# A change to a kernel

A Trainium2 kernel in raw Bass. Each change is traced through the code before it is run; then its result is given, and at the end why.

## The inputs

From the reference program:

~~~python
D_MODEL = 1024
BATCH = 1
SEQ = 512
DEPTH = 1
CHUNK = 64
Q_BLOCK = 128
SB_HEADS = 8
SB_HD = 64
SB_DIM = SB_HEADS * SB_HD
ML_HEADS = 4
ML_HD = 128
ML_DIM = ML_HEADS * ML_HD
CONV_W = 4
MEM_LEN = 256
MEM_HEADS = 4
MEM_HD = 128
MEM_DIM = MEM_HEADS * MEM_HD
N_BRANCH = 3
N_KEYS = 128
N_EXPERTS = N_KEYS * N_KEYS
PEER_HEADS = 8
PEER_QDIM = 256
PEER_HALF = PEER_QDIM // 2
PEER_TOPK = 16
PEER_BLOCK = 128
EPS = 1e-6
IN_COLS = 3 * SB_DIM + 3 * ML_DIM + 2 * ML_HEADS + ML_DIM + MEM_DIM + N_BRANCH * D_MODEL
kernel_name = "hybrid_stickbreak_mlstm_memxattn_peer"
_drawn_inputs = setup_inputs
def setup_inputs(seed: int = 0) -> dict:
    key = jax.random.key(seed)
    ks = jax.random.split(key, 26)
    def nrm(k, shape, scale):
        return jax.random.normal(k, shape, jnp.float32) * scale
    L = DEPTH
    return {
        "x": nrm(ks[0], (BATCH, SEQ, D_MODEL), 1.0),
        "mem": nrm(ks[1], (BATCH, MEM_LEN, D_MODEL), 1.0),
        "g_mix": 1.0 + nrm(ks[2], (L, D_MODEL), 0.1),
        "w_in": nrm(ks[3], (L, D_MODEL, IN_COLS), D_MODEL ** -0.5),
        "b_igate": nrm(ks[4], (L, ML_HEADS), 0.1),
        "b_fgate": 3.0 + nrm(ks[5], (L, ML_HEADS), 0.5),
        "conv_w": nrm(ks[6], (L, CONV_W, 2 * ML_DIM), 0.5),
        "conv_b": nrm(ks[7], (L, 2 * ML_DIM), 0.02),
        "ml_norm_g": 1.0 + nrm(ks[8], (L, ML_HD), 0.1),
        "mem_norm_g": 1.0 + nrm(ks[9], (L, D_MODEL), 0.1),
        "w_mem_kv": nrm(ks[10], (L, D_MODEL, 2 * MEM_DIM), D_MODEL ** -0.5),
        "q_norm_g": 1.0 + nrm(ks[11], (L, MEM_HD), 0.1),
        "k_norm_g": 1.0 + nrm(ks[12], (L, MEM_HD), 0.1),
        "w_sb_o": nrm(ks[13], (L, SB_DIM, D_MODEL), SB_DIM ** -0.5),
        "w_ml_o": nrm(ks[14], (L, ML_DIM, D_MODEL), ML_DIM ** -0.5),
        "w_mem_o": nrm(ks[15], (L, MEM_DIM, D_MODEL), MEM_DIM ** -0.5),
        "b_gate": nrm(ks[16], (L, N_BRANCH * D_MODEL), 0.1),
        "w_out": nrm(ks[17], (L, D_MODEL, D_MODEL), D_MODEL ** -0.5),
        "g_ffn": 1.0 + nrm(ks[18], (L, D_MODEL), 0.1),
        "w_peer_q": nrm(ks[19], (L, D_MODEL, PEER_HEADS * PEER_QDIM), D_MODEL ** -0.5),
        "peer_k1": nrm(ks[20], (L, PEER_HEADS, N_KEYS, PEER_HALF), PEER_HALF ** -0.5),
        "peer_k2": nrm(ks[21], (L, PEER_HEADS, N_KEYS, PEER_HALF), PEER_HALF ** -0.5),
        "peer_u": nrm(ks[22], (L, N_EXPERTS, D_MODEL), D_MODEL ** -0.5),
        "peer_v": nrm(ks[23], (L, N_EXPERTS, D_MODEL), 0.5),
    }
def setup_inputs(seed=0):
    import zlib
    import numpy as np
    out = dict(_drawn_inputs(seed))
    spreads = {}
    factors = {'b_igate': 64.0, 'conv_b': 3.348, 'q_norm_g': 3.16, 'k_norm_g': 3.259}
    for name, (base, spread) in spreads.items():
        noise = np.random.default_rng([zlib.crc32(name.encode()), seed]).standard_normal(out[name].shape)
        drawn = base * np.exp(spread * noise) if base else spread * noise
        out[name] = __import__('jax').numpy.asarray(drawn.astype(out[name].dtype))
    for name, factor in factors.items():
        out[name] = (out[name] * factor).astype(out[name].dtype)
    return out
~~~

## The kernel

This version passes the check below. Parts that the changes do not touch are left out, as marked.

~~~python
from contextlib import ExitStack
import concourse.bass as bass
import numpy as np
from concourse import mybir
F32 = mybir.dt.float32
F32R = mybir.dt.float32r
BF16 = mybir.dt.bfloat16
U32 = mybir.dt.uint32
ALU = mybir.AluOpType
ACT = mybir.ActivationFunctionType
AX = mybir.AxisListType
P = 128
T = 512
TT = T // P
D = 1024
KD = D // P
MEM = 256
MT = MEM // P
SBH, SBD = 8, 64
MLH = 4
NH = 4
HD = 128
BANK = 512
CAUSAL_AT = [0, 512, 1024, 896]
# ... lines 25 to 30 left out
NEG = -3.0e38
GT = 8
PAIR = 2
# ... lines 34 to 39 stand in the diff
N_GATE = N_TOP + PER_BLOCK * (NBLK // 4)
PAIRS = SBH // 2
MASKED = -1.0e30
EARLY = (N_GATE + 8, N_GATE + 12, N_GATE + 16)
SPREAD = 128.0
KEEP = 1.0 - 1.0 / SPREAD
I_T, I_IF, I_N, I_KV, I_G, I_BR, I_OUT, I_PQ = 0, 16, 17, 33, 41, 65, 77, 85
ITEMS = 101
# ... lines 48 to 54 stand in the diff
    if n in KV_AT:
        n = I_KV + KV_AT.index(n)
    elif I_KV <= n < I_G + GATES_IN_KV:
        n = I_G + (n - I_KV - 2) // 3
    return n + 1 if n > I_IF else n
EXP_AFTER, TURN_AFTER = (10, 20, 31, 44), (20, 33, 45, 52)
C_MIX, C_MEM, C_FFN, C_BGATE, C_CONVW, C_CONVB, C_MLG, C_QG, C_KG, NCOLS = 0, 8, 16, 24, 48, 80, 88, 89, 90, 91
def at_least(eng, sem, value):
    if isinstance(value, int) and value <= 0:
        return
    eng.wait_ge(sem, value)
def build(nc, A, out, gates_dram, pre_dram, acts_dram):
    ctx = ExitStack()
    with ctx:
        def sb(name, cols, dt=F32, rows=P):
            return ctx.enter_context(nc.sbuf_tensor(name, [rows, cols], dt))
        def sem(name):
            return ctx.enter_context(nc.semaphore(name))
        ident = sb("ident", P)
# ... lines 74 to 76 left out
        eps_col = sb("eps_col", 1)
# ... lines 78 to 81 left out
        roots = sb("roots", 64)
# ... lines 83 to 87 left out
        def carve(name, at, size, dt=F32):
# ... lines 89 to 99 left out
        w_raw = carve("w_raw", 14336, 4096)
# ... lines 101 to 127 left out
        pre_stage = carve("pre_stage", 5120, 1024)
# ... lines 129 to 166 left out
        xr4 = parts(xT_r, KD, T)
# ... lines 168 to 173 left out
        raw3 = w_raw.rearrange("p (s c) -> p s c", c=D)
        wr4 = w_r.rearrange("p (s w c) -> p s w c", s=2, w=2)
# ... lines 176 to 200 left out
        r_abs, r_f, r_lf, r_b, r_a, r_max, r_m, r_zero = (row(n) for n in range(8))
# ... lines 202 to 236 left out
        ps = ctx.enter_context(nc.psum_tensor("ps", [P, 8 * BANK], F32))
        def bank(b, n=1):
# ... lines 239 to 244 stand in the diff
        squared, rooted, scaled = sem("squared"), sem("rooted"), sem("scaled")
        turned, xT_hi, xT_out, memT_hi, memT_out = (
            sem("turned"), sem("xT_hi"), sem("xT_out"), sem("memT_hi"), sem("memT_out"))
# ... lines 248 to 254 stand in the diff
        pre_stored = [sem(f"pre_stored{s}") for s in range(2)]
        pre_back = [sem(f"pre_back{s}") for s in range(4)]
        y_hi, y_lo, m_hi, m_lo = sem("y_hi"), sem("y_lo"), sem("m_hi"), sem("m_lo")
        if_ln = sem("if_ln")
        rows_made, thr_made, cols_turned, cols_out = sem("rows_made"), sem("thr_made"), sem("cols_turned"), sem("cols_out")
# ... lines 260 to 287 left out
        u_hi, u_done, gelu_done = sem("u_hi"), sem("u_done"), sem("gelu_done")
        u_lo, u_lo_dve = sem("u_lo"), sem("u_lo_dve")
# ... lines 290 to 296 stand in the diff
                eng.wait_ge(w_lo_dve, made_by_dve + 1)
            elif not isinstance(n, int) or n >= 0:
                eng.wait_ge(w_lo_ready, n + (1 - made_by_dve))
        def wait_low_u(eng, n):
            if isinstance(n, int) and n < N_TOP:
                at_least(eng, u_lo, n + 1)
            else:
                eng.wait_ge(u_lo_dve, n - (N_TOP - 1))
        block = ctx.enter_context(nc.Block())
        @block.gpsimd
        def _(pool):
            pool.memset(ident[:, :], 0.0).then_inc(const_set, 1)
            pool.memset(neg_tri[:, :], -1.0).then_inc(const_set, 1)
            pool.memset(neg_ones[:, :], -1.0).then_inc(const_set, 1)
            pool.memset(eps_col[:, :], EPS).then_inc(const_set, 1)
# ... lines 312 to 322 left out
            def keep_causal(buf, done):
# ... lines 324 to 327 left out
                ins.then_inc(done, 1)
            def low_ws(base, count):
# ... lines 330 to 336 stand in the diff
                    with pool.Fori(0, count // 4) as o:
# ... lines 338 to 344 stand in the diff
            for h in range(MLH):
                pool.wait_ge(e_ready, h + 1)
                keep_causal(ew[h], e_masked)
            low_ws(I_G + 18, I_PQ + 1 - I_G - 18)
            pool.wait_ge(h_normed, 2 * TT)
            low_ws(I_PQ + 1, ITEMS - I_PQ - 1)
            pool.wait_ge(w_lo_ready, ITEMS - len(DVE_LOW))
            pool.iota(iota3, pattern=[[1, NKEYS], [0, PAIR]], base=0, channel_multiplier=0,
                      allow_small_or_imprecise_dtypes=True).then_inc(const_made, 1)
            for n in range(N_TOP):
                pool.wait_ge(u_hi, n + 1)
                pool.tensor_tensor(u2[n % 4][:, 1, :], u_raw[n % 4], u2[n % 4][:, 0, :].bitcast(F32),
                                   ALU.subtract).then_inc(u_lo, 1)
        @block.sync
# ... lines 359 to 365 stand in the diff
            load_item(0, 0)
            sp.dma_start(cols[:, :], A["cols"]).then_inc(params_in, 16)
            sp.dma_start(bif[:, :], A["bif"]).then_inc(params_in, 16)
            for s in range(1, 4):
                load_item(s, s)
# ... lines 371 to 384 stand in the diff
            for m in range(24):
                while loaded <= gate_at(m) + 4:
                    load_item(loaded, loaded % 4)
# ... lines 388 to 392 left out
                sp.wait_ge(pre_out, m + 1)
                sp.dma_start(pre_dram[m // 2, :, (m % 2) * T:(m % 2 + 1) * T],
                             pre_stage[:, (m % 2) * T:(m % 2 + 1) * T]).then_inc(pre_stored[m % 2], 16)
# ... lines 396 to 433 left out
            sp.wait_ge(item_done, I_OUT)
            for n in range(2):
                load_u(n, n)
            sp.wait_ge(hT_done, KD)
# ... lines 438 to 488 left out
            with sp.Fori(1, NCH // 2 - 1) as j:
# ... lines 490 to 500 left out
            sp.wait_ge(stored, 16 * (TT + 1))
        @block.tensor
# ... lines 503 to 511 stand in the diff
                        pe.wait_ge(landed, k + 1)
                    for ww, wa in PARTS:
                        ins = pe.matmul(bank(b), wr4[:, s, ww, k * P:(k + 1) * P], act[:, wa, k, :],
                                        start=k == 0 and ww + wa == 0, stop=k == KD - 1 and ww == 1)
                ins.then_inc(item_done, 1)
            def n_item(n, s, j, b0, act, tiles, landed=None):
                take_item(n)
                for k in range(2):
                    if landed is not None:
                        pe.wait_ge(landed, (2 * j + k) // 2 + 1)
                    for t in range(tiles):
                        for ww, wa in PARTS:
                            ins = pe.matmul(bank(b0 + t), act[:, wa, 2 * j + k, t * P:(t + 1) * P],
                                            wr4[:, s, ww, k * BANK:(k + 1) * BANK],
                                            start=j == 0 and k == 0 and ww + wa == 0,
                                            stop=j == 3 and k == 1 and ww == 1, skip_group_check=True)
# ... lines 528 to 533 stand in the diff
                    ins = turn(bank(k)[:, i * P:(i + 1) * P], xs3[:, i, k * P:(k + 1) * P])
                    if i == TT - 1:
                        ins.then_inc(turned, 1)
            for n in range(4):
                t_item(n, n % 2, n, xr4, landed=xT_out if n == 0 else None)
            pe.wait_ge(scaled, TT + MT)
            for k in range(KD):
                for i in range(MT):
                    ins = turn(bank(4 + k // 2)[:, (k % 2 * MT + i) * P:(k % 2 * MT + i + 1) * P],
                               mems3[:, i, k * P:(k + 1) * P])
                ins.then_inc(turned, 1)
            with pe.Fori(1, I_IF // 4) as i:
                for s in range(4):
# ... lines 547 to 553 stand in the diff
                elif b == 1:
                    pe.wait_ge(proj_out, I_IF)
                    pe.wait_ge(rows_made, 1)
                elif b >= 2:
                    pe.wait_ge(n_out, (b - 1) * TT)
                for j in range(4):
                    n = I_N + 4 * b + j
# ... lines 561 to 569 stand in the diff
                for j in range(4):
                    n = KV_AT[4 * b + j]
                    n_item(n, n % 2, j, (4, 2)[b], mr4, MT)
# ... lines 573 to 577 left out
            def turn_rows():
                pe.wait_ge(thr_made, 1)
                pe.wait_ge(y_out, PAIRS - 1)
                for i, r in enumerate((r_a, r_m)):
                    for t in range(TT):
                        at = (i * TT + t) * 4
                        ins = turn(bank(6)[:, at:at + 4], r[:, t * P:(t + 1) * P], 4)
                ins.then_inc(cols_turned, 1)
            def causal(s, kt, q0=None):
                q0 = kt if q0 is None else q0
                at = s * 3 * BANK + CAUSAL_AT[kt] + (q0 - kt) * P
# ... lines 589 to 605 left out
            def sb_suffix(h):
                for w, made in enumerate((keep_hi, keep_lo)):
                    pe.wait_ge(made, h + 1)
                    for kt in range(TT):
                        upto = TT if h < 2 else min(kt + 2, TT)
                        for k2 in range(kt, upto):
                            behind = rest_r if h >= 2 and kt else ones_r
# ... lines 613 to 646 left out
            def ml_values(h):
                pe.wait_ge(w_ready, h + 1)
                for t in range(TT):
                    at = (h % 2 * 3 + t // 2) * BANK + (t % 2) * (HD + 1)
# ... lines 651 to 662 left out
            pe.wait_ge(num_out, MLH)
# ... lines 664 to 674 left out
            def mem_scores(h):
                at_least(pe, mexp_ready, h - 1)
                for t in range(TT):
                    at = (h % 2) * 2 * BANK + t * MEM
# ... lines 679 to 711 left out
            def branch(b):
                pe.wait_ge(y_lo, b + 1)
                for i in range(4):
                    n, b0 = I_BR + i, 2 * i
                    take_item(b * 4 + n, len(DVE_LOW))
                    if isinstance(b, int) and b == 0:
                        pe.wait_ge(*((mlT_out, 2), (mlT_out, MLH), (mpT_out, NH), (my_out, NH))[i])
                    else:
                        pe.wait_ge(br_used, b * 8 + (2 * i - 6))
                    for e in range(2):
                        for k in range(4):
                            for ww, wa in PARTS:
                                at = (wa * 4 + k) * T
# ... lines 725 to 807 left out
            pe.wait_ge(x2_made, KD)
# ... lines 809 to 812 left out
            def gate_group(g, s):
                pe.wait_ge(oh_ready, g + 1)
                at_least(pe, gate_out, g if s % 4 == 0 else g - 2)
                for q in range(GT):
                    for w in range(2):
                        at = (2 + 2 * (s % 4 % 3)) * BANK + q * P
# ... lines 819 to 840 left out
            def landed(s):
# ... lines 842 to 860 left out
        def _(act):
            steps = [0]
            def link(ins):
                steps[0] += 1
                ins.then_inc(act_step, 1)
                act.wait_ge(act_step, steps[0])
# ... lines 867 to 872 left out
            for dst, src in ((tri_r, neg_tri[:, :]), (ones_r, neg_ones[:, :]), (ident_bf, ident[:, :]), (mask_bf, mask)):
                act.activation(dst, src, ACT.Copy).then_inc(sb_consts, 1)
            def root_x(i):
                act.activation(roots[:, i:i + 1], sums[:, i:i + 1], ACT.Sqrt, bias=eps_col[:, :],
                               scale=1.0 / D).then_inc(rooted, 1)
# ... lines 878 to 887 left out
            def mem_norm():
# ... lines 889 to 891 left out
                act.activation(roots[:, TT:S_Q], sums[:, TT:S_Q], ACT.Sqrt, bias=eps_col[:, :],
                               scale=1.0 / D).then_inc(rooted, 1)
            def high_w(n, q):
                act.wait_ge(w_in[q], (n // 4 + 1) * 16 if isinstance(n, int) else n * 4 + (16 - 4 * q))
# ... lines 896 to 902 stand in the diff
                act.activation(xr4[:, 0, k, :], bank(k), ACT.Copy,
                               scale=cols[:, C_MIX + k:C_MIX + k + 1]).then_inc(xT_hi, 1)
            for n in range(4):
                act.wait_ge(item_done, n + 1)
                act.activation(projT3[:, n, :], bank(n), ACT.Copy, scale=SBD ** -0.5).then_inc(proj_out, 1)
                high_w(n + 2, (n + 2) % 4)
                if n == 0:
                    mem_norm()
            def project(i, last=False):
                for s in range(4):
                    act.wait_ge(item_done, i * 4 + (s + 1))
                    act.activation(projT[:, bass.ds((i * 4 + s) * T, T)], bank(s), ACT.Copy).then_inc(proj_out, 1)
                    if last and s == 2:
                        act.wait_ge(if_in, 16)
                        act.wait_ge(w_in[I_IF % 4], (I_IF // 4 + 1) * 16)
                        link(act.activation(raw3[:, I_IF % 4, :].rearrange("p (k c) -> p k c", c=P)[:, :, 32:32 + MLH],
                                            wf_raw.rearrange("p (k c) -> p k c", c=MLH), ACT.Copy))
                    high_w(i * 4 + (s + 2), (s + 2) % 4)
            with act.Fori(1, I_IF // 4 - 1) as i:
                project(i)
# ... lines 923 to 937 stand in the diff
                        act.activation(projT3[:, 8 + g, :], conv_out[:, g % 2, :], ACT.Silu).then_inc(silu_done, 1)
            for n in range(I_KV + 2, gate_at(2) + 4):
                high_w(n, n % 4)
            act.wait_ge(qk_squared, 2)
            act.activation(roots[:, S_Q:S_ML], sums[:, S_Q:S_ML], ACT.Sqrt, bias=eps_col[:, :],
                           scale=1.0 / HD).then_inc(qk_rooted, 1)
            high_w(I_G + 4, (I_G + 4) % 4)
            high_w(I_G + 5, (I_G + 5) % 4)
            def region(s):
                return ps[:, s * 3 * BANK:s * 3 * BANK + CAUSAL]
            def ln_pair(p):
                act.wait_ge(z_ready, p + 1)
                for h in range(2):
                    step(act.activation(lk[h], region(h), ACT.Abs))
# ... lines 952 to 960 stand in the diff
            def hi_part(h):
                act.wait_ge(*((keep_ready, h + 1) if h < 2 else (keep_summed, h - 1)))
                act.activation(lkr[0][h % 2], lk[h % 2], ACT.Copy).then_inc(keep_hi, 1)
            def exp_part(h):
                act.wait_ge(suffix_done, h + 1)
                at_least(act, y_done, h // 2)
                act.activation(aw[h % 2], region(h % 2), ACT.Exp).then_inc(a_ready, 1)
# ... lines 968 to 973 stand in the diff
                hi_part(2 * p)
                hi_part(2 * p + 1)
                high_ws(n, n + 1)
# ... lines 977 to 982 stand in the diff
            high_ws(I_G + 18, I_G + 19)
            act.activation(ml_o, ml_o, ACT.Sigmoid).then_inc(sig_o, 1)
            high_ws(I_G + 20, I_G + 21)
            act.wait_ge(ml_squared, 1)
            act.activation(roots[:, S_ML:S_H], sums[:, S_ML:S_H], ACT.Sqrt, bias=eps_col[:, :],
                           scale=1.0 / HD).then_inc(ml_rooted, 1)
            high_ws(I_G + 22)
            act.wait_ge(qk_normed, 1)
            for h in range(NH):
                act.wait_ge(qkT_done, h + 1)
                act.activation(mem_qT3[:, h, :], bank(h), ACT.Copy, scale=qg_scaled[:, 0:1]).then_inc(qkT_out, 1)
            act.wait_ge(qkT_done, NH + 1)
            act.activation(mem_kT, bank(4, 2), ACT.Copy, scale=cols[:, C_KG:C_KG + 1]).then_inc(qkT_out, 1)
            act.wait_ge(y_out, PAIRS)
            act.activation(y_r[:, 0:2048], y_sbT, ACT.Copy).then_inc(y_hi, 1)
            high_ws(I_G + 23)
            def mem_exp(h):
                act.wait_ge(mmax_ready, h + 1)
                at_least(act, mpT_done, h - 1)
                for t in range(TT):
                    at = (h % 2) * 2 * BANK + t * MEM
# ... lines 1004 to 1010 left out
            for h in range(NH):
                act.wait_ge(mpT_done, h + 1)
                at_least(act, my_done, h - 1)
                act.activation(probsT[:, h % 2, :, :], bank(4, 2).rearrange("p (m t) -> p m t", t=T),
                               ACT.Copy).then_inc(mpT_out, 1)
# ... lines 1016 to 1019 left out
            for h in range(MLH):
                act.wait_ge(mlT_done, h + 1)
                act.activation(yT[1][:, h, :], bank(h), ACT.Copy, scale=cols[:, C_MLG:C_MLG + 1]).then_inc(mlT_out, 1)
            act.wait_ge(mlT_out, MLH)
            act.activation(y_r[:, 4096:6144], y_mlT, ACT.Copy).then_inc(y_hi, 1)
            act.wait_ge(my_out, NH)
            act.wait_ge(y_lo, 2)
            act.activation(y_r[:, 8192:10240], y_memT, ACT.Copy).then_inc(y_hi, 1)
# ... lines 1028 to 1030 left out
            def merged_hi(q):
                act.wait_ge(gated, 10 + 2 * q)
                act.activation(merged_r[:, q * D:(q + 1) * D], mergedT[:, q * D:(q + 1) * D], ACT.Copy).then_inc(m_hi, 1)
# ... lines 1034 to 1055 left out
            for t in range(TT):
                c_ = slice(S_H + t, S_H + t + 1)
                link(square_h(1, t))
                act.activation(roots[:, c_], sums[:, c_], ACT.Sqrt, bias=sums[:, S_H + 8 + t:S_H + 9 + t],
                               scale=1.0 / D).then_inc(h_rooted, 1)
            high_w(I_PQ + 1, (I_PQ + 1) % 4)
            for k in range(KD):
                act.wait_ge(hT_done, k + 1)
                g_ = cols[:, C_FFN + k:C_FFN + k + 1]
                act.activation(hr4[:, 0, k, :], bank(k), ACT.Copy, scale=g_).then_inc(hT_hi, 1)
            def score_copy(g, s):
                act.wait_ge(score_done, g + 1)
                at_least(act, score_used, g - 1)
                act.activation(sc3[:, s % 2, :], bank(4 + s % 2), ACT.Copy).then_inc(score_out, 1)
            def high_u(n, s):
                act.wait_ge(u_in[s], (n - s) * 4 + 16 if isinstance(n, int) else n * 4 + (16 - 4 * s))
                at_least(act, u_done, n - 3)
                act.activation(u2[s][:, 0, :], u_raw[s], ACT.Copy, scale=KEEP).then_inc(u_hi, 1)
            def queries(i, last=False):
                for s in range(4):
                    act.wait_ge(item_done, i * 4 + (I_PQ + s + 1))
                    at_least(act, score_done, i * 4 + (s - 3))
                    act.activation(qryT3[:, s, :], bank(s), ACT.Copy).then_inc(pq_out, 1)
# ... lines 1079 to 1093 left out
            act.wait_ge(item_done, ITEMS)
            high_u(1, 1)
            score_copy(15, 15)
            def gate_exp(t):
                act.wait_ge(cand_top, t + 1)
                act.activation(lists[t % 2].gate, lists[t % 2].gate, ACT.Exp).then_inc(cand_exp, 1)
# ... lines 1100 to 1106 left out
            def gate_copy(g, i):
                act.wait_ge(gate_done, g + 1)
                act.activation(stage4[:, i // 4 % 2, :, (i % 4) * GT:(i % 4 + 1) * GT],
                               bank(2 + 2 * (i % 4 % 3), 2).rearrange("p (q k) -> p k q", k=NKEYS),
                               ACT.Copy).then_inc(gate_out, 1)
# ... lines 1112 to 1129 left out
            def prepare(n, s):
                act.wait_ge(v_in[s], (n - s) * 4 + 16 if isinstance(n, int) else n * 4 + (16 - 4 * s))
                at_least(act, down_done, n - 3)
                act.activation(v2[s][:, 0, :], vr[:, s, :], ACT.Copy, scale=KEEP).then_inc(v_hi, 1)
                act.wait_ge(w_full, n + 1)
                act.activation(w2[:, s, 0, :], wf[:, s % 2, :], ACT.Copy, scale=1.0 / SPREAD).then_inc(w_hi, 1)
# ... lines 1136 to 1145 left out
            with act.Fori(1, NCH) as c:
# ... lines 1147 to 1149 left out
        def _(dve):
            steps = [0]
            def link(ins):
                steps[0] += 1
                ins.then_inc(dve_step, 1)
                dve.wait_ge(dve_step, steps[0])
            dve.wait_ge(const_made, 4)
            dve.tensor_tensor(rest_r, neg_ones[:, :], neg_tri[:, :], ALU.subtract).then_inc(rest_made, 1)
# ... lines 1158 to 1167 stand in the diff
                dve.wait_ge(xT_hi, k + 1)
                dve.scalar_tensor_tensor(out=xr4[:, 1, k, :], in0=bank(k), scalar=cols[:, C_MIX + k:C_MIX + k + 1],
                                         in1=xr4[:, 0, k, :].bitcast(F32), op0=ALU.mult,
                                         op1=ALU.subtract).then_inc(xT_out, 1)
            dve.wait_ge(rooted, TT + 1)
            link(dve.reciprocal(rstd[:, TT:S_Q], roots[:, TT:S_Q]))
# ... lines 1174 to 1176 left out
            for k in range(KD):
                g_ = cols[:, C_MEM + k:C_MEM + k + 1]
                dve.wait_ge(turned, KD + k // 2 * 2 + 2)
# ... lines 1180 to 1182 left out
                dve.scalar_tensor_tensor(out=mr4[:, 1, k, :], in0=src, scalar=g_,
                                         in1=mr4[:, 0, k, :].bitcast(F32), op0=ALU.mult,
                                         op1=ALU.subtract).then_inc(memT_out, 1)
            def conv(g):
                dve.wait_ge(proj_out, 8 + g + 1)
                at_least(dve, silu_done, g - 1)
                x_, y_ = projT3[:, 8 + g, :], conv_out[:, g % 2, :]
                w = [cols[:, C_CONVW + g * 4 + k:C_CONVW + g * 4 + k + 1] for k in range(4)]
                link(dve.tensor_scalar(y_, x_, w[3], cols[:, C_CONVB + g:C_CONVB + g + 1], ALU.mult, ALU.add))
                for k in range(3):
                    lag = 3 - k
                    ins = dve.scalar_tensor_tensor(out=y_[:, lag:T], in0=x_[:, 0:T - lag], scalar=w[k],
                                                   in1=y_[:, lag:T], op0=ALU.mult, op1=ALU.add)
# ... lines 1196 to 1201 stand in the diff
            link(dve.tensor_tensor(r_lf, r_f, r_abs, ALU.subtract))
# ... lines 1203 to 1214 stand in the diff
                conv(2 * b + 1)
                dve.wait_ge(item_done, I_N + 4 * b + 4)
                for t in range(TT):
# ... lines 1218 to 1223 left out
                    if b == 3 and t == 1:
                        low_w(I_KV + 1)
            low_w(I_KV + 2)
            dve.wait_ge(n_out, 4 * TT)
            link(dve.tensor_tensor(qk_squares[:, 0:2048], mem_q, mem_q, ALU.mult))
            dve.tensor_reduce(sums[:, S_Q:S_K], qk_squares[:, 0:2048].rearrange("p (g c) -> p g c", c=HD), AX.X,
                              ALU.add).then_inc(qk_squared, 1)
# ... lines 1231 to 1237 stand in the diff
                dst = mem_k3 if t < MT else mem_v3
                dve.tensor_copy(dst[:, t % MT, :], bank((4, 2)[t // MT] + t % MT)).then_inc(n_out, 1)
            take_gate(0)
            low_w(I_KV + 4)
            low_w(I_KV + 5)
# ... lines 1243 to 1246 left out
            dve.tensor_reduce(sums[:, S_K:S_ML], qk_squares[:, 2048:3072].rearrange("p (g c) -> p g c", c=HD), AX.X,
                              ALU.add).then_inc(qk_squared, 1)
            take_gate(1)
            low_w(I_KV + 7)
# ... lines 1251 to 1267 left out
            def keep(h):
                dve.wait_ge(ln_ready, h + 1)
                dve.scalar_tensor_tensor(out=lk[h % 2], in0=region(h % 2), scalar=0.0, in1=lk[h % 2],
                                         op0=ALU.max, op1=ALU.add).then_inc(keep_ready, 1)
# ... lines 1272 to 1274 left out
                for k in (2, 1):
                    at = CAUSAL_AT[k] + P
# ... lines 1277 to 1281 left out
            def low_part(h):
                dve.wait_ge(keep_hi, h + 1)
                dve.tensor_tensor(lkr[1][h % 2], lk[h % 2], lkr[0][h % 2].bitcast(F32), ALU.subtract).then_inc(keep_lo, 1)
# ... lines 1285 to 1322 left out
            def divide(h):
# ... lines 1324 to 1331 left out
                for t in range(TT):
                    at = (h % 2 * 3 + t // 2) * BANK + (t % 2) * (HD + 1)
# ... lines 1334 to 1343 left out
            dve.wait_ge(num_out, MLH)
            link(dve.tensor_tensor(squares, y_ml, y_ml, ALU.mult))
            dve.tensor_reduce(sums[:, S_ML:S_H], squares.rearrange("p (g c) -> p g c", c=HD), AX.X,
                              ALU.add).then_inc(ml_squared, 1)
# ... lines 1348 to 1369 left out
            dve.tensor_tensor(y_r[:, 2048:4096], y_sbT, y_r[:, 0:2048].bitcast(F32), ALU.subtract).then_inc(y_lo, 1)
# ... lines 1371 to 1382 left out
            for b in (1, 2):
                dve.wait_ge(y_hi, b + 1)
                dve.tensor_tensor(y_r[:, b * 4096 + 2048:(b + 1) * 4096], (y_sbT, y_mlT, y_memT)[b],
                                  y_r[:, b * 4096:b * 4096 + 2048].bitcast(F32), ALU.subtract).then_inc(y_lo, 1)
# ... lines 1387 to 1400 left out
            def merged_lo(q):
                dve.wait_ge(m_hi, q + 1)
                dve.tensor_tensor(merged_r[:, 4096 + q * D:4096 + (q + 1) * D], mergedT[:, q * D:(q + 1) * D],
                                  merged_r[:, q * D:(q + 1) * D].bitcast(F32), ALU.subtract).then_inc(m_lo, 1)
# ... lines 1405 to 1413 left out
            def add_x(b, t):
                c_ = slice(b * BANK, (b + 1) * BANK)
                dve.tensor_tensor(h3[:, t, c_], bank(4 * b + t), xa3[:, t, c_], ALU.add).then_inc(h_out, 1)
# ... lines 1417 to 1423 left out
            dve.wait_ge(item_done, I_OUT + 4)
# ... lines 1425 to 1427 left out
            dve.tensor_scalar(sums[:, S_H + 8:S_H + 12], sums[:, S_H + 4:S_H + 8], 1.0 / D, EPS, ALU.mult,
                              ALU.add).then_inc(h_biased, 1)
            for t in range(TT):
                if t < TT - 1:
                    dve.wait_ge(out_tile, t + 1)
                else:
                    dve.wait_ge(item_done, I_OUT + 8)
# ... lines 1435 to 1439 left out
            for k in range(KD):
                g_ = cols[:, C_FFN + k:C_FFN + k + 1]
                dve.wait_ge(hT_hi, k + 1)
                dve.scalar_tensor_tensor(out=hr4[:, 1, k, :], in0=bank(k), scalar=g_, in1=hr4[:, 0, k, :].bitcast(F32),
                                         op0=ALU.mult, op1=ALU.subtract).then_inc(hT_out, 1)
            for k in range(KD):
                dve.wait_ge(hT_out, k + 1)
                dve.scalar_tensor_tensor(out=x2[:, k, :], in0=hr4[:, 1, k, :].bitcast(F32), scalar=SPREAD,
                                         in1=hr4[:, 0, k, :].bitcast(F32), op0=ALU.mult,
                                         op1=ALU.add).then_inc(x2_made, 1)
            def top16(vals, idx, width, src, src2):
                n = len(vals)
                def at(x, g):
# ... lines 1453 to 1485 left out
            def winners(t):
                L = lists[t % 2]
                b_ = best_v.rearrange("p (h r) -> p h r", r=TOPK)
                dve.tensor_tensor(L.gate.rearrange("p (h r) -> p h r", r=TOPK), b_,
                                  b_[:, :, 0:1].broadcast_to([P, PH, TOPK]), ALU.subtract).then_inc(cand_top, 1)
# ... lines 1491 to 1513 left out
            def take_lists(t):
# ... lines 1515 to 1518 left out
                dve.tensor_tensor(e_bf[:, 3, c_], bank(2)[:, 2 * P:3 * P], e_bf[:, 2, c_],
                                  ALU.subtract).then_inc(list_out, 1)
# ... lines 1521 to 1534 left out
            def one_hots(g, i):
                s, t0 = i % 8, g * GT
                at_least(dve, gate_done, g - 7)
# ... lines 1538 to 1543 left out
                at_least(dve, oh_ready, g)
                dve.tensor_tensor(oh_spare, iota4, rows_of(1), ALU.is_equal).then_inc(e2_ready, 1)
                dve.wait_ge(e2_ready, g + 1)
                dve.tensor_tensor(oh_tiles[3 * s + 1], oh_spare, rows_of(2), ALU.mult)
                dve.tensor_tensor(oh_tiles[3 * s + 2], oh_spare, rows_of(3), ALU.mult).then_inc(oh_ready, 1)
            def low_u(n, s):
# ... lines 1550 to 1559 stand in the diff
                    n = j * PER_BLOCK + (N_TOP + 3 * b)
# ... lines 1561 to 1567 stand in the diff
            gate_blocks(NBLK // 4 - 1, 3)
            for n in range(N_GATE - 2, N_GATE + 1):
                low_u(n, n % 4)
            def prepare_four(c, par, first=0, last=CH):
                for s in range(first, last):
# ... lines 1573 to 1576 left out
                    at_least(dve, w_lo, n - 1)
# ... lines 1578 to 1581 left out
                    dve.tensor_tensor(v2[s][:, 1, :], vr[:, s, :], v2[s][:, 0, :].bitcast(F32),
                                      ALU.subtract).then_inc(v_lo, 1)
                    dve.wait_ge(w_hi, n + 1)
                    dve.scalar_tensor_tensor(out=w2[:, s, 1, :], in0=w2[:, s, 0, :].bitcast(F32),
                                             scalar=-KEEP * SPREAD, in1=wf[:, s % 2, :], op0=ALU.mult,
                                             op1=ALU.add).then_inc(w_lo, 1)
# ... lines 1588 to 1598 left out
            for q in range(TT - 1):
                dve.wait_ge(tile_done, q + 1)
                dve.scalar_tensor_tensor(out=h3[:, q, :], in0=bank(2 * q, 2), scalar=SPREAD, in1=h3[:, q, :],
                                         op0=ALU.mult, op1=ALU.add).then_inc(flushed, 1)
            for h in range(2):
                c_ = slice(h * BANK, (h + 1) * BANK)
                dve.wait_ge(tile_done, TT + h)
                dve.scalar_tensor_tensor(out=h3[:, TT - 1, c_], in0=bank(2 * TT - 2 + h), scalar=SPREAD,
                                         in1=h3[:, TT - 1, c_], op0=ALU.mult, op1=ALU.add).then_inc(flushed, 1)
# ... lines 1608 to 1657 left out
~~~

## The check

Each version is built for the chip and then run in the instruction-level simulator with its race detector on. The run must end, and the outputs must be finite and agree with the reference within bounds. A version can fail by a data race, a semaphore race, a deadlock, NaN or inf, wrong values, a read of memory that it has not written, or a refusal by the build. The simulator fills memory that was never written with NaN and refuses most reads of bytes that still belong to an earlier tile.

## Change 1, to the kernel above

~~~diff
--- before.py
+++ after.py
@@ -34,6 +34,7 @@
 BLK = 32
 NBLK = T // BLK
 CH = 4
+WARM_TURNS = 32
 NCH = NKEYS // CH
 RING, N_PRE = 0, NKEYS
 N_TOP, PER_BLOCK = 56, 12
@@ -48,7 +49,10 @@
 PARTS = ((0, 0), (0, 1), (1, 0))
 KV_AT = (33, 34, 36, 37, 39, 40, 42, 43)
 GATES_IN_KV = 4
-DVE_LOW = tuple(I_KV + d for d in (1, 2, 4, 5, 7, 8, 10, 11))
+GATE_ASIDE = 5
+def gate_bank(m):
+    return 6 if m == GATE_ASIDE else 7
+DVE_LOW = (0, I_IF + 1) + tuple(I_KV + d for d in (1, 2, 4, 5, 7, 8, 10, 11))
 def gate_at(m):
     return I_KV + 2 + 3 * m if m < GATES_IN_KV else I_G + m
 def weights_of(n):
@@ -239,6 +243,7 @@
             return ps[:, b * BANK:(b + n) * BANK]
         const_set, const_made = sem("const_set"), sem("const_made")
         max_out, max_in, if_in, f_row = sem("max_out"), sem("max_in"), sem("if_in"), sem("f_row")
+        if_low, f_sum = sem("if_low"), sem("f_sum")
         params_in, keys_in, xa_in = sem("params_in"), sem("keys_in"), sem("xa_in")
         x_in = [sem(f"x_in{i}") for i in range(TT)]
         mem_in = sem("mem_in")
@@ -248,7 +253,7 @@
         act_step, dve_step, pool_step = sem("act_step"), sem("dve_step"), sem("pool_step")
         w_in = [sem(f"w_in{s}") for s in range(4)]
         w_hi_ready, w_lo_ready, item_done = sem("w_hi_ready"), sem("w_lo_ready"), sem("item_done")
-        w_lo_dve = sem("w_lo_dve")
+        w_lo_dve, w_one_hi = sem("w_lo_dve"), sem("w_one_hi")
         h_half, h_biased = sem("h_half"), sem("h_biased")
         proj_out, n_out, pq_out, h_out, out_tile = sem("proj_out"), sem("n_out"), sem("pq_out"), sem("h_out"), sem("out_tile")
         pre_out, sig_done, br_used, gated = sem("pre_out"), sem("sig_done"), sem("br_used"), sem("gated")
@@ -290,7 +295,7 @@
         v_hi, v_lo, w_full, w_hi, w_lo = sem("v_hi"), sem("v_lo"), sem("w_full"), sem("w_hi"), sem("w_lo")
         down_done, tile_done, flushed, stored = sem("down_done"), sem("tile_done"), sem("flushed"), sem("stored")
         CONSTS = 6
-        def wait_low_w(eng, n, made_by_dve=0):
+        def wait_low_w(eng, n, made_by_dve=1):
             if isinstance(n, int):
                 made_by_dve = sum(d < n for d in DVE_LOW)
             if isinstance(n, int) and n in DVE_LOW:
@@ -330,7 +335,7 @@
                 def four(o, m):
                     for q in range(m):
                         n = base + q
-                        pool.wait_ge(w_hi_ready, o * 4 + (n + 1))
+                        pool.wait_ge(w_hi_ready, o * 4 + n)
                         pool.tensor_tensor(wr4[:, n % 2, 1, :], raw3[:, n % 4, :], wr4[:, n % 2, 0, :].bitcast(F32),
                                            ALU.subtract).then_inc(w_lo_ready, 1)
                 if count >= 4:
@@ -338,7 +343,20 @@
                         four(o, 4)
                 if count % 4:
                     four(count // 4, count % 4)
-            low_ws(0, I_KV + 1)
+            pool.wait_ge(w_in[1], 16)
+            pool.wait_ge(w_lo_dve, 1)
+            pool.tensor_copy(wr4[:, 1, 0, :], raw3[:, 1, :]).then_inc(w_one_hi, 1)
+            pool.wait_ge(w_one_hi, 1)
+            pool.tensor_tensor(wr4[:, 1, 1, :], raw3[:, 1, :], wr4[:, 1, 0, :].bitcast(F32),
+                               ALU.subtract).then_inc(w_lo_ready, 1)
+            low_ws(2, I_IF - 2)
+            pool.wait_ge(w_hi_ready, I_IF)
+            raw_k = raw3[:, I_IF % 4, :].rearrange("p (k c) -> p k c", c=P)
+            hi_k = wr4[:, I_IF % 2, 0, :].rearrange("p (k c) -> p k c", c=P)
+            for i, done in ((0, if_low), (32, w_lo_ready)):
+                pool.tensor_tensor(hi_k[:, :, 64 + i:64 + i + MLH], raw_k[:, :, i:i + MLH],
+                                   hi_k[:, :, i:i + MLH].bitcast(F32), ALU.subtract).then_inc(done, 1)
+            low_ws(I_IF + 2, I_KV - 1 - I_IF)
             for n in (I_KV + 3, I_KV + 6, I_KV + 9):
                 low_ws(n, 1)
             low_ws(I_KV + 12, I_G + 6 - I_KV)
@@ -359,7 +377,7 @@
         def _(sp):
             for i in range(TT):
                 sp.dma_start(xs3[:, i, :], A["x"][i * P:(i + 1) * P, :]).then_inc(x_in[i], 16)
-            def load_item(n, s, skip=0, made_by_dve=0):
+            def load_item(n, s, skip=0, made_by_dve=1):
                 wait_low_w(sp, n - 4, made_by_dve)
                 w = weights_of(n) if isinstance(n, int) else n + skip
                 sp.dma_start(raw3[:, s, :], A["w"][w]).then_inc(w_in[s], 16)
@@ -371,14 +389,16 @@
             sp.dma_start(mems3, A["mem"].rearrange("(t p) d -> p t d", p=P)).then_inc(mem_in, 16)
             sp.dma_start(wf_raw.rearrange("p (k c) -> p k c", c=MLH),
                          A["w"][I_IF + 1].rearrange("p (k c) -> p k c", c=P)[:, :, 0:MLH]).then_inc(if_in, 16)
-            with sp.Fori(1, I_IF // 4) as i:
+            for n in range(4, 8):
+                load_item(n, n % 4)
+            with sp.Fori(2, I_IF // 4) as i:
                 for s in range(4):
                     load_item(i * 4 + s, s)
-            for s in range(4):
-                load_item(I_IF + s, s)
-            with sp.Fori((I_IF + 4) // 4, (I_KV - 1) // 4) as i:
+            for n in range(I_IF, I_IF + 8):
+                load_item(n, n % 4)
+            with sp.Fori((I_IF + 8) // 4, (I_KV - 1) // 4) as i:
                 for s in range(4):
-                    load_item(i * 4 + s, s, 1)
+                    load_item(i * 4 + s, s, 1, 2)
             sp.wait_ge(rows_made, 1)
             sp.dma_start(acts_dram[0, 0:4, :], r_max).then_inc(max_out, 16)
             loaded = I_KV - 1
@@ -503,9 +523,9 @@
         def _(pe):
             def turn(dst, src, rows_=P):
                 return pe.transpose(dst, src, ident[0:rows_, 0:rows_])
-            def take_item(n, made_by_dve=0):
+            def take_item(n, made_by_dve=1):
                 wait_low_w(pe, n, made_by_dve)
-            def t_item(n, s, b, act, landed=None, made_by_dve=0):
+            def t_item(n, s, b, act, landed=None, made_by_dve=1):
                 take_item(n, made_by_dve)
                 for k in range(KD):
                     if landed is not None:
@@ -528,6 +548,8 @@
                 ins.then_inc(item_done, 1)
             pe.wait_ge(const_set, CONSTS)
             pe.wait_ge(const_made, 4)
+            for i in range(WARM_TURNS):
+                turn(bank(7)[:, 0:P], ident[:, :])
             for i in range(TT):
                 pe.wait_ge(scaled, i + 1)
                 for k in range(KD):
@@ -547,7 +569,13 @@
                     pe.wait_ge(proj_out, i * 4 + (s - 3))
                     t_item(i * 4 + s, s % 2, s, xr4)
             pe.wait_ge(proj_out, I_IF - 3)
-            t_item(I_IF, 0, 0, xr4)
+            take_item(I_IF)
+            pe.wait_ge(if_low, 1)
+            for k in range(KD):
+                for wa in range(2):
+                    ins = pe.matmul(bank(0), wr4[:, I_IF % 2, 0, k * P:(k + 1) * P], xr4[:, wa, k, :],
+                                    start=k == 0 and wa == 0, stop=k == KD - 1 and wa == 1)
+            ins.then_inc(item_done, 1)
             for b in range(4):
                 if b == 0:
                     pe.wait_ge(memT_out, KD)
@@ -561,9 +589,9 @@
                     n_item(n, n % 2, j, 4 * (1 - b % 2), xr4, TT)
             pe.wait_ge(n_out, 3 * TT)
             def gate_item(m):
-                at_least(pe, pre_out, m)
+                at_least(pe, pre_out, m - (m == GATE_ASIDE))
                 n = gate_at(m)
-                t_item(n, n % 2, 7, xr4)
+                t_item(n, n % 2, gate_bank(m), xr4)
             for b in range(2):
                 if b == 1:
                     pe.wait_ge(n_out, 4 * TT)
@@ -896,7 +924,6 @@
                 at_least(act, item_done, n - 1)
                 act.activation(wr4[:, q % 2, 0, :], raw3[:, q, :], ACT.Copy).then_inc(w_hi_ready, 1)
             high_w(0, 0)
-            high_w(1, 1)
             act.wait_ge(params_in, 32)
             for k in range(KD):
                 act.wait_ge(turned, k + 1)
@@ -923,15 +950,18 @@
             project(I_IF // 4 - 1, last=True)
             high_w(I_N + 1, (I_N + 1) % 4)
             act.wait_ge(item_done, I_N)
-            act.activation(r_zero, bank(0)[32:32 + MLH, :], ACT.Copy).then_inc(f_row, 1)
-            act.wait_ge(f_row, 1)
+            for dst, at in ((r_zero, 32), (r_f, 96), (r_max, 64)):
+                act.activation(dst, bank(0)[at:at + MLH, :], ACT.Copy).then_inc(f_row, 1)
+            act.wait_ge(f_sum, 1)
             link(act.activation(r_abs, r_zero, ACT.Abs, bias=bif[:, 1:2]))
             link(act.activation(r_abs, r_abs, ACT.Exp, scale=-1.0))
+            high_w(I_N + 2, (I_N + 2) % 4)
             act.activation(r_abs, r_abs, ACT.Ln, bias=1.0).then_inc(if_ln, 1)
             for b in range(4):
                 for j in range(4):
                     n = I_N + 4 * b + j + 2
-                    high_w(n, n % 4)
+                    if n > I_N + 2:
+                        high_w(n, n % 4)
                     if j >= 2:
                         g = 2 * b + j - 2
                         act.wait_ge(conv_done, g + 1)
@@ -952,9 +982,6 @@
                 for h in range(2):
                     act.wait_ge(act_step, steps[0] - 1)
                     step(act.activation(lk[h], lk[h], ACT.Exp, scale=-1.0))
-                if p == 0:
-                    act.wait_ge(rows_made, 1)
-                    act.activation(r_m, r_m, ACT.Exp, scale=-1.0).then_inc(thr_made, 1)
                 for h in range(2):
                     act.wait_ge(act_step, steps[0] - 1 + h)
                     act.activation(lk[h], lk[h], ACT.Ln, bias=1.0).then_inc(ln_ready, 1)
@@ -968,6 +995,7 @@
             def high_ws(*ns):
                 for n in ns:
                     high_w(n, n % 4)
+            act.activation(roots[:, 61:62], eps_col[:, :], ACT.Exp)
             for p in range(PAIRS):
                 ln_pair(p)
                 n = I_G + GATES_IN_KV + 3 * p + 2
@@ -977,6 +1005,9 @@
                 exp_part(2 * p)
                 exp_part(2 * p + 1)
                 high_ws(n + 2)
+                if p == 0:
+                    act.wait_ge(rows_made, 1)
+                    act.activation(r_m, r_m, ACT.Exp, scale=-1.0).then_inc(thr_made, 1)
             for h in range(MLH):
                 act.wait_ge(d_ready, h + 1)
                 act.activation(ew[h], ew[h], ACT.Exp, scale=-1.0).then_inc(e_ready, 1)
@@ -1158,10 +1189,15 @@
             dve.wait_ge(x_in[1], 16)
             dve.scalar_tensor_tensor(out=work[:, D:2 * D], in0=xs3[:, 1, :], scalar=1.0, in1=xs3[:, 1, :], op0=ALU.mult,
                                      op1=ALU.mult, accum_out=sums[:, 1:2]).then_inc(squared, 1)
+            def low_w(n):
+                dve.wait_ge(w_hi_ready, max(n, 1))
+                dve.tensor_tensor(wr4[:, n % 2, 1, :], raw3[:, n % 4, :], wr4[:, n % 2, 0, :].bitcast(F32),
+                                  ALU.subtract).then_inc(w_lo_dve, 1)
             for i in range(TT):
                 dve.wait_ge(rooted, i + 1)
                 link(dve.reciprocal(rstd[:, i:i + 1], roots[:, i:i + 1]))
                 dve.tensor_scalar(xs3[:, i, :], xs3[:, i, :], rstd[:, i:i + 1], None, ALU.mult).then_inc(scaled, 1)
+            low_w(0)
             dve.wait_ge(params_in, 32)
             dve.tensor_scalar(qg_scaled[:, :], cols[:, C_QG:C_QG + 1], HD_SCALE, None, ALU.mult).then_inc(q_scaled, 1)
             for k in range(KD):
@@ -1196,6 +1232,9 @@
                     if k < 2:
                         link(ins)
                 ins.then_inc(conv_done, 1)
+            low_w(I_IF + 1)
+            dve.wait_ge(f_row, 3)
+            dve.tensor_tensor(r_zero, r_zero, r_f, ALU.add).then_inc(f_sum, 1)
             dve.wait_ge(if_ln, 1)
             link(dve.tensor_scalar(r_f, r_zero, bif[:, 1:2], 0.0, ALU.add, ALU.min))
             dve.memset(r_zero, 0.0)
@@ -1203,12 +1242,9 @@
             link(dve.tensor_tensor_scan(r_b, r_lf, r_zero, 0.0, ALU.add, ALU.add))
             link(dve.scalar_tensor_tensor(out=r_a, in0=bank(0)[0:4, :], scalar=bif[:, 0:1], in1=r_b,
                                           op0=ALU.add, op1=ALU.subtract))
+            link(dve.tensor_tensor(r_a, r_a, r_max, ALU.add))
             link(dve.tensor_tensor_scan(r_max, r_a, r_a, 0.0, ALU.max, ALU.max))
             dve.tensor_tensor(r_m, r_b, r_max, ALU.add).then_inc(rows_made, 1)
-            def low_w(n):
-                dve.wait_ge(w_hi_ready, n + 1)
-                dve.tensor_tensor(wr4[:, n % 2, 1, :], raw3[:, n % 4, :], wr4[:, n % 2, 0, :].bitcast(F32),
-                                  ALU.subtract).then_inc(w_lo_dve, 1)
             natural = [sb_v3, None, ml_o3, mem_q3]
             for b in range(4):
                 conv(2 * b)
@@ -1231,7 +1267,7 @@
             def take_gate(m):
                 dve.wait_ge(item_done, gate_at(m) + 1)
                 at_least(dve, pre_stored[m % 2], m // 2 * 16)
-                dve.tensor_scalar(pre_stage[:, (m % 2) * T:(m % 2 + 1) * T], bank(7),
+                dve.tensor_scalar(pre_stage[:, (m % 2) * T:(m % 2 + 1) * T], bank(gate_bank(m)),
                                   cols[:, C_BGATE + m:C_BGATE + m + 1], None, ALU.add).then_inc(pre_out, 1)
             def take_kv(t):
                 dve.wait_ge(item_done, KV_AT[4 * (t // MT) + 3] + 1)
@@ -1550,10 +1586,10 @@
                 dve.wait_ge(u_hi, n + 1)
                 dve.tensor_tensor(u2[s][:, 1, :], u_raw[s], u2[s][:, 0, :].bitcast(F32),
                                   ALU.subtract).then_inc(u_lo_dve, 1)
-            def four_hots(g, i, low):
+            def four_hots(g, i, low, behind=1):
                 for d in range(4):
                     one_hots(g + d, i + d)
-                    if d == 1:
+                    if d == behind:
                         low()
             def gate_blocks(j, last=4):
                 for b in range(last):
@@ -1561,7 +1597,7 @@
                     low_u(n + 1, (3 * b + 1) % 4)
                     four_hots(j * 16 + (4 * b + 4), 4 * b + 4, lambda: low_u(n + 2, (3 * b + 2) % 4))
                     low_u(n + 3, (3 * b + 3) % 4)
-            four_hots(0, 0, lambda: low_u(N_TOP, N_TOP % 4))
+            four_hots(0, 0, lambda: low_u(N_TOP, N_TOP % 4), 3)
             gate_blocks(0)
             with dve.Fori(1, NBLK // 4 - 1) as j:
                 gate_blocks(j)
~~~

### Trace

1. Hunks in order.
- WARM_TURNS: 32 transposes into bank 7.
- `gate_bank`: gate 5 moves to bank 6. DVE_LOW gains 0 and 17.
- New semaphores: if_low, f_sum, w_one_hi.
- wait_low_w default becomes 1. low_ws waits `o * 4 + n`.
- Pool makes item 1's high and low parts, and writes item 16's low parts into columns 64 and 96 of its high tile.
- SP unrolls items 4-7 and 16-23.
- PE item 16 becomes 16 matmuls. gate_item's wait is relaxed for gate 5.
- ACT drops high_w(1), copies three rows, moves high_w(19), moves the r_m Exp, and adds an Exp into roots column 61.
- DVE gains low_w(0), low_w(17), the f sum and the r_a sum. `low_w` is defined earlier.
- four_hots gains `behind`.

2. w_hi_ready counts. ACT now makes 0, 2, 3, and so on, so item n >= 2 brings the count to n and item 0 to 1. `max(n, 1)` and `o * 4 + n` both match. low_ws(2, 14): the loop's first trip covers items 2-5 and the last 10-13; the tail four(3, 2) covers 14 and 15. low_ws(18, 16) covers 18-33. Counts agree.

3. w_lo_ready counts. Pool makes 1..16, then 18..33, then 36, 39, 42, 45 onward. Item 16 increments once, through the second pair of its loop. PE item 16 waits 16 + (1 - 1) = 16, which is right. Item 18 has made_by_dve 2, so it waits 17: sixteen plus itself. Item 36 has 4 (0, 17, 34, 35), so it waits 33 = 32 + 1. The final Pool wait is 101 - 10 = 91 = all Pool items. w_lo_dve gives item 0 at 1, 17 at 2, 34 at 3.

4. Symbolic loops. PE `pe.Fori(1, I_IF // 4)`, items 4..15, default 1: item n waits n. SP Fori(2, 4), loads 8..15, waits for lows 4..11 at 4..11. SP Fori(6, 8), loads 24..31 with made_by_dve 2, waits for 20..27 at 19..26; Pool's count at item 20 is 19. Loads 16..23 are ints; load 21 waits w_lo_dve >= 2, which is item 17's. `branch` passes len(DVE_LOW), now 10.

5. Item 1 on Pool. Could raw slot 1 or wr4 slot 1 be touched unordered? `pool.wait_ge(w_in[1], 16)` covers the DMA. The copy is separated from the subtract by `pool.wait_ge(w_one_hi, 1)`. Load 5 waits w_lo_ready >= 1, so w_in[1] cannot pass 16 early. PE's wait on the low implies the high. high_w(3) waits item_done >= 2, after item 1's matmuls. The wait on w_lo_dve >= 1 follows DVE's scaling, which follows ACT's roots and hence high_w(0); the removed high_w(1) had no item wait to lose. The copy and subtract touch SBUF only, legal for Pool.

6. Item 16. ACT links wf_raw into columns 32..35, then high_w(16) writes the whole high tile and brings the count to 16. Pool waits for 16, then writes columns 64..67 and 96..99. Could PE read those early? `take_item(I_IF)` plus `pe.wait_ge(if_low, 1)` cover both writes. Output rows 0, 32, 64, 96 then hold high i, high f, low i, low f, each times both halves of x, so their pairwise sums give the full product. Bank 0's previous reader was item 12, covered by proj_out >= 13. Load 20 overwrites raw slot 0 after w_lo_ready 16, which follows the earlier Pool subtract on the queue: each Q7 core runs its share in order, and completion needs all eight cores. high_w(18) waits item_done >= 17.

7. Item 17 on DVE. low_w(17) waits w_hi_ready >= 17. high_w(17) is the last call in project(3), needing item_done >= 16, so slot 1 is free. It sits before `dve.wait_ge(f_row, 3)`. ACT's high_w(19) between Exp and Ln needs item 17 done, which needs memT_out and low 17, both issued earlier on DVE, and not if_ln. Is there a cycle? None. The loop skips 19 by `if n > I_N + 2`, keeping high order 18, 19, 20.

8. Gate rows. ACT writes r_zero, r_f, r_max; DVE waits for 3, adds, raises f_sum; ACT waits for it before Abs. DVE's later reads of r_zero and write of r_f follow if_ln, which follows f_sum, so the same-engine hazard is closed through ACT. r_a is linked, r_max added and linked, then the scan overwrites r_max. PE's reuse of bank 0 waits rows_made and proj_out. The Trainium skill's warning that DVE's drain does not protect a read after write is met by these links.

9. r_m Exp moved later. `turn_rows` waits thr_made and then y_out >= PAIRS - 1, so pair 0 does not need it. The removed early rows_made wait guarded nothing else: ACT has already waited qk_squared >= 2, issued by DVE after rows_made. high_ws(n + 2) ahead of it needs only gate 6.

10. roots column 61. The visible layout gives S_Q = 6, S_ML = 30, S_H = 46 if the groups follow the visible reductions; roots reach 49. Column 61 of 64 is free, and eps_col was already read by ACT.

11. Warm transposes follow the constant waits. Bank 7 is later rewritten by PE itself before ACT waits `turned`. Nobody reads the warm result.

12. Gate 5 in bank 6, waiting pre_out >= 4. Who last used bank 6? Item group b = 2 used banks 4-7, and `pe.wait_ge(n_out, 3 * TT)` precedes the gates; KV uses 4, 5, 2, 3; sb regions use 0-5. Bank 7 for gate 6 waits pre_out >= 6, so gate 5 has been read by then. Does the next writer of bank 6 wait for DVE's take_gate(5)? The visible one, turn_rows, comes after y_out 3. ACT does high_ws(I_G + 7), needing gate 5's matmuls done, before exp_part(0). The y matmul lines and the place of take_gate(5) are left out, so an earlier writer cannot be checked.

13. four_hots with behind 3 places low_u(56) after one_hots(3). The four one-hots need gate_done of at most -4, so none waits on PE; the low is only later.

14. Weighing. Counts agree on all sampled items, every new buffer has a wait, and no cycle appears. The riskiest new access is gate 5 in bank 6: its entry is closed by `pe.wait_ge(n_out, 3 * TT)`, and its exit before gate 6 by pre_out >= 6, with the y lines unseen. The forecast is a pass, the residual risk being a race on bank 6.

Verdict before the run: it passes the check (chance of passing: 77 in 100).

### Result

The version passed the check. It also gave the right result on a Trainium2 chip.

## Why change 1 passed

A near version failed with a data race:

~~~text
RaceCondition: Single-core race (core 0)
WRITE(w_raw) without proper synchronization with prior op READ(w_raw) which is DVE instruction #40, but this WRITE is only synchronized with DVE instructions through #23. The current op is SDMA packets on HWDGE queue of SP (qSPDynamicHW) engines 0,1,2,3,4,5,6,7,8,9,10,11,12,13,14,15 (#29 on engine 0).
Prior Instruction I-8966 : DVE TensorTensor wait:S[w_hi_ready]>=17 out=[dt.float32r@w_r_set+3072:[[4096, 128], [1, 1024]]] in=[dt.float32@w_raw_set+1024:[[4096, 128], [1, 1024]], dt.float32@w_r_set+2048:[[4096, 128], [1, 1024]]] op=AluOpType.subtract  update:S[w_lo_dve]++1
[cut]
~~~

From that version to this one:

~~~diff
--- before.py
+++ after.py
@@ -395,9 +395,9 @@
                 for s in range(4):
                     load_item(i * 4 + s, s)
-            for s in range(4):
-                load_item(I_IF + s, s)
-            with sp.Fori((I_IF + 4) // 4, (I_KV - 1) // 4) as i:
+            for n in range(I_IF, I_IF + 8):
+                load_item(n, n % 4)
+            with sp.Fori((I_IF + 8) // 4, (I_KV - 1) // 4) as i:
                 for s in range(4):
-                    load_item(i * 4 + s, s, 1)
+                    load_item(i * 4 + s, s, 1, 2)
             sp.wait_ge(rows_made, 1)
             sp.dma_start(acts_dram[0, 0:4, :], r_max).then_inc(max_out, 16)
~~~

The easiest place to break is the reload of raw slot 1, whose old data, item 17's, is now read by DVE in `low_w(I_IF + 1)` instead of by Pool. In this version load 21 is a Python int, so `wait_low_w` sees 17 in `DVE_LOW` and issues `eng.wait_ge(w_lo_dve, made_by_dve + 1)`, that is `w_lo_dve` >= 2. DVE's first increment is item 0 and its second is item 17.

In the near version load 21 lay in the Fori, with the default `made_by_dve=1`. It waited for `w_lo_ready` >= 17 + (1 - 1) = 17. Pool makes items 1 to 16 and then 18, so the 17th increment is item 18's. High 18 needs only item 16's matmuls, so nothing ordered the load behind that DVE subtract.

The message fits: the DVE subtract waits `w_hi_ready` >= 17 and reads `w_raw_set+1024`, slot 1. The writing DMA is likely load 21, as the message does not name the item. Unrolling through load 23 closes this; the Fori then starts at load 24, and `made_by_dve` 2 gives 19 for item 20, exactly Pool's count.

The rule comes from the code: a semaphore count raised by one engine's compute orders that engine's compute up to the increment and what the engine has itself waited for, not another engine's work that it has not waited for.

The trace in hindsight. The forecast was right. Step 4 decided it: "load 21 waits w_lo_dve >= 2, which is item 17's", with the later loop recounted at 19..26. Step 1's "SP unrolls items 4-7 and 16-23" overstates the change: loads 16 to 19 were already Python ints, so only 4-7 and 20-23 are newly unrolled. Step 5's "follows ACT's roots and hence high_w(0)" does not hold, as ACT issues its roots before `high_w(0, 0)`; the printed close is `low_w(0)` waiting `w_hi_ready` >= 1. Step 10's column layout is partly inferred. Step 12 left an earlier writer of bank 6 open; the simulator's race detector met no race there, and the chip run gave the right result.

To carry over. When one item of a numbered stream moves to another engine, check every wait that stands for that item, above all those inside a symbolic loop, where a plain offset can be met by the next item's increment.
